# A change to a kernel

A Trainium2 kernel in raw Bass. Each change is traced through the code before it is run; then its result is given, and at the end why.

## The inputs

From the reference program:

~~~python
D_MODEL = 1024
BATCH = 1
SEQ = 512
DEPTH = 1
RET_HEADS = 4
RET_DK = 128
RET_DV = 128
RET_WIDTH = RET_HEADS * RET_DV
RET_CHUNK = 128
ROPE_BASE = 10000.0
DIFF_HEADS = 4
DIFF_DK = 64
DIFF_DV = 128
DIFF_WIDTH = DIFF_HEADS * DIFF_DV
Q_BLOCK = 128
MIX_WIDTH = RET_WIDTH + DIFF_WIDTH
COL_SIZES = (RET_HEADS * RET_DK, RET_HEADS * RET_DK, RET_WIDTH, RET_WIDTH,
             DIFF_HEADS * 2 * DIFF_DK, DIFF_HEADS * 2 * DIFF_DK, DIFF_WIDTH)
IN_COLS = sum(COL_SIZES)
COL_SPLITS = tuple(int(s) for s in np.cumsum(COL_SIZES)[:-1])
PEER_HEADS = 8
PEER_N_KEYS = 128
PEER_N_EXPERTS = PEER_N_KEYS * PEER_N_KEYS
PEER_D_QUERY = 256
PEER_D_HALF = PEER_D_QUERY // 2
PEER_TOPK = 16
PEER_TOKEN_CHUNK = 128
DEEPNORM_ALPHA = (2.0 * DEPTH) ** 0.25
DEEPNORM_BETA = (8.0 * DEPTH) ** -0.25
LN_EPS = 1e-5
kernel_name = "hymba_retnet_diffattn_peer_deepnorm"
_drawn_inputs = setup_inputs
def setup_inputs(seed: int = 0) -> dict:
    key = jax.random.key(seed)
    ks = jax.random.split(key, 24)
    nrm = lambda k, shape, s: jax.random.normal(k, shape, jnp.float32) * s
    L = DEPTH
    beta = DEEPNORM_BETA
    col_scale = jnp.concatenate([
        jnp.full((COL_SIZES[0] + COL_SIZES[1],), 1.0),
        jnp.full((COL_SIZES[2],), beta),
        jnp.full((COL_SIZES[3] + COL_SIZES[4] + COL_SIZES[5],), 1.0),
        jnp.full((COL_SIZES[6],), beta),
    ]).astype(jnp.float32)
    w_in = nrm(ks[1], (L, D_MODEL, IN_COLS), D_MODEL ** -0.5) * col_scale
    return {
        "x": nrm(ks[0], (BATCH, SEQ, D_MODEL), 1.0),
        "w_in": w_in,
        "ret_gn_g": 1.0 + nrm(ks[2], (L, RET_WIDTH), 0.02),
        "ret_gn_b": nrm(ks[3], (L, RET_WIDTH), 0.02),
        "diff_lambda_q1": nrm(ks[4], (L, DIFF_DK), 0.1),
        "diff_lambda_k1": nrm(ks[5], (L, DIFF_DK), 0.1),
        "diff_lambda_q2": nrm(ks[6], (L, DIFF_DK), 0.1),
        "diff_lambda_k2": nrm(ks[7], (L, DIFF_DK), 0.1),
        "diff_subln_g": 1.0 + nrm(ks[8], (L, DIFF_WIDTH), 0.02),
        "w_out": nrm(ks[9], (L, MIX_WIDTH, D_MODEL), MIX_WIDTH ** -0.5 * beta),
        "ln1_g": 1.0 + nrm(ks[10], (L, D_MODEL), 0.02),
        "ln1_b": nrm(ks[11], (L, D_MODEL), 0.02),
        "peer_w_query": nrm(ks[12], (L, D_MODEL, PEER_HEADS * PEER_D_QUERY), D_MODEL ** -0.5),
        "peer_sub_keys": nrm(ks[13], (L, PEER_HEADS, 2, PEER_N_KEYS, PEER_D_HALF), PEER_D_HALF ** -0.5),
        "peer_u": nrm(ks[14], (L, PEER_N_EXPERTS, D_MODEL), D_MODEL ** -0.5),
        "peer_v": nrm(ks[15], (L, PEER_N_EXPERTS, D_MODEL), beta),
        "ln2_g": 1.0 + nrm(ks[16], (L, D_MODEL), 0.02),
        "ln2_b": nrm(ks[17], (L, D_MODEL), 0.02),
    }
def setup_inputs(seed=0):
    import zlib
    import numpy as np
    out = dict(_drawn_inputs(seed))
    spreads = {}
    factors = {'ret_gn_g': 3.17, 'ret_gn_b': 3.066, 'diff_subln_g': 2.763, 'ln2_g': 2.856, 'ln2_b': 2.874}
    for name, (base, spread) in spreads.items():
        noise = np.random.default_rng([zlib.crc32(name.encode()), seed]).standard_normal(out[name].shape)
        drawn = base * np.exp(spread * noise) if base else spread * noise
        out[name] = __import__('jax').numpy.asarray(drawn.astype(out[name].dtype))
    for name, factor in factors.items():
        out[name] = (out[name] * factor).astype(out[name].dtype)
    return out
~~~

## The kernel

This version passes the check below. Parts that the changes do not touch are left out, as marked.

~~~python
import concourse.bass as bass
from concourse import mybir
from contextlib import ExitStack
fp32 = mybir.dt.float32
i32 = mybir.dt.int32
u32 = mybir.dt.uint32
ALU = mybir.AluOpType
ACT = mybir.ActivationFunctionType
AX = mybir.AxisListType
P = 128
S = 512
D = 1024
KD = D // P
NB = S // P
H = 4
HW = 512
DK = 64
HC = 16
PH = 8
TOPK = 16
E = PH * TOPK
ALPHA = 2.0 ** 0.25
LAMBDA_INIT = 0.8 - 0.6
EPS = 1e-5
LOWEST = -3.0e38
MASKED = -1.0e30
WAVES = [[0], [1, 2, 3]]
NW = 2
NW0 = 4
RING = 16
HALF = 4
HALVES = E // HALF
FIRST_V = 20
PE_GROUPS = list(range(12))
DVE_GROUPS = [j for j in range(HALVES) if j not in PE_GROUPS]
A_QUAD, B_QUAD, C_QUAD, D_QUAD = range(4)
WHERE = {}
# ... lines 38 to 43 left out
LATER = "V0 U20 V1 U21 V2 U22 V3 U23 V4 U24 U25 V5 U26 U27 V6 U28 U29 U30 V7 U31 V8 V12 V9 V13 V14 V15 V16 V10 V17 V18 V11"
ROWS = ([("U", k) for k in range(FIRST_V)] + [(row[0], int(row[1:])) for row in LATER.split()]
        + [("V", k) for k in range(19, HALVES)])
AT = {row: p for p, row in enumerate(ROWS)}
WIDE_FROM = FIRST_V
QUAD_AT = [WHERE[row] for row in ROWS]
NF = (NB - 1) * E
NS = 18
EARLY, LATE = 6, 14
FG = 4
ND = 6
QUARTER = E // 4
RQ, RK, RV, RG, DQ, DKK, DV = range(7)
WIN, WOUT, WQ = 7, 2, 4
PER_WAVE = WIN + WOUT + WQ
ORDER = [[RQ, DQ, DKK, RK, RV, RG, DV], [RQ, RK, RV, RG, DQ, DKK, DV]]
PIECES = 4
W_SLOTS = [0, 1, 2, 3, 0, 1, 2, 0, 1, 2, 0, 1, 0] + [3] + [i % NW for i in range(1, PER_WAVE)]
def proj_fills():
    out = []
    for w, blocks in enumerate(WAVES):
        for g in ORDER[w]:
            if g in (DQ, DKK):
                out += [(w, g, h, "act") for h in (range(H) if w else [None])]
            else:
                out += [(w, g, b, "dve" if g in (RQ, RK, RG) else "act") for b in blocks]
    return out
FILLS = proj_fills()
N0 = len([f for f in FILLS if f[0] == 0])
AHEAD = range(N0, N0 + len(WAVES[1]))
TURN_AFTER = {1: 0, 4: 1} | {AHEAD.stop + i: 2 + i for i in range(2 * len(AHEAD))}
def takes(n, who):
    return sum(f[3] == who for f in FILLS[:n])
def rots(n):
    return sum(f[1] in (RQ, RK) for f in FILLS[:n])
def gates(n):
    return sum(f[1] == RG for f in FILLS[:n])
def fill_of(w, g):
    return [n for n, f in enumerate(FILLS) if f[:2] == (w, g)][-1]
WEIGH_AT = [None, (2, 1), (3, 1)]
OUT, TURN, ROW = "out", "turn", "row"
BESIDE = {1: [[(ROW, 0)], [(ROW, 1)], [(ROW, 2)], [(ROW, 3)], [(ROW, 4)]],
          2: [[(OUT, 0)], [(OUT, 1)], [(ROW, 5)], [(TURN, 1), (ROW, 6)], [(ROW, 7)]],
          3: [[(OUT, 0)], [(OUT, 1)], [(ROW, 8)], [(TURN, 2), (ROW, 9)], [(ROW, 10)]]}
BEFORE_QUERY = 11
BESIDE_HEAD = {1: 5, 2: 5, 3: 4}
AFTER_NORM = {1: 4, 2: 3, 3: 11}
def tiles_before(b):
    return b * (b + 1) // 2
def ring_slots(p):
    return range(QUAD_AT[p] * HALF, (QUAD_AT[p] + 1) * HALF)
def used(p):
    return QUAD_AT[:p + 1].count(QUAD_AT[p])
def landed(p):
    return 16 * used(p)
def uses_of(quad):
    return QUAD_AT.count(quad)
WEIGH = [(0, 2), (2, 3), (3, 4)]
def weighed_by(j):
    return [n for n, (lo, hi) in enumerate(WEIGH) if lo <= j * HALF // QUARTER < hi][0] + 1
def slot_of(table, e):
    p = AT[table, e // HALF]
    return ring_slots(p)[e % HALF], used(p)
def build(nc, x, xT, w_in, ret_gn_g, ret_gn_b, lq1, lk1, lq2, lk2, subln_g, w_out, ln1_g, ln1_b,
          w_query, keysT, uv, ln2_g, ln2_b, decay, rope, ident_in, mask_in, decay_far, out):
    ctx = ExitStack()
    with ctx:
        def sb(name, shape, dt=fp32):
            return ctx.enter_context(nc.sbuf_tensor(name, shape, dt))
        def sem(name):
            return ctx.enter_context(nc.semaphore(name))
        arena = sb("arena", [P, NS * 2 * D])
        fused = [arena[:, i * 2 * D:(i + 1) * 2 * D] for i in range(NS)]
        def part(at, n, pattern=None, **sizes):
            piece = arena[:, at:at + n]
            return piece.rearrange(pattern, **sizes) if pattern else piece
        K = 2 * D
# ... lines 121 to 124 left out
        dqT = part(3 * K, 1536, "p (h t) -> p h t", h=H)
        swish = part(3 * K + 1536, 1536, "p (i n) -> p i n", i=3)
        work = part(3 * K + 3072, D)
        dec = part(5 * K, D, "p (c n) -> p c n", c=2)
        gn = part(5 * K + D, 1536, "p (i n) -> p i n", i=3)
        attn = part(6 * K + 512, 1536)
        keys = part(7 * K, K, "p (c n) -> p c n", c=HC)
        wt = part(8 * K, 4 * K, "p (i k n) -> p i k n", i=NW, k=KD)
        first_T = part(12 * K, D, "p (k t) -> p k t", k=KD)
        rest_T = part(12 * K + D, 3 * D, "p (k t) -> p k t", k=KD)
        wts = ([wt[:, i, :, :] for i in range(NW)]
               + [part((14 + 2 * i) * K, 2 * K, "p (k n) -> p k n", k=KD) for i in range(NW0 - NW)])
        probs = attn[:, 0:2 * HW].rearrange("p (c n) -> p c n", c=2)
        aT = attn[:, 2 * HW:3 * HW]
        qq = attn[:, :].rearrange("p (i t) -> p i t", i=4)
        sT = wide[:, :].rearrange("p (j n) -> p j n", j=NB)
        mixT = wide[:, 0:D].rearrange("p (k t) -> p k t", k=KD)
        xs = sb("xs", [P, NB, D])
        kT = sb("kT", [P, H, S])
        rv = sb("rv", [P, NB, HW])
        kT_flat = kT[:].rearrange("p h n -> p (h n)")
        rv_flat = rv[:].rearrange("p b n -> p (b n)")
        ring = ([part(14 * K + r * D, D) for r in range(8)]
                + [kT_flat[:, 0:D], kT_flat[:, D:2 * D], rv_flat[:, 0:D], rv_flat[:, D:2 * D]]
                + [part(2 * K, D), part(2 * K + D, D), part(5 * K, D), part(D, D)])
        dkT = sb("dkT", [P, H, S])
        lng = sb("lng", [P, 2, D])
        ident = sb("ident", [P, P])
        mask = sb("mask", [P, P])
        best_v = sb("best_v", [P, 4, TOPK])
        best_i = sb("best_i", [P, 4, TOPK], u32)
        cand = sb("cand", [P, 2 * TOPK * TOPK])
        top_v = sb("top_v", [P, 2, TOPK])
        top_p = sb("top_p", [P, 2 * TOPK], u32)
        half_f = sb("half_f", [P, 4, TOPK])
        pos_u = sb("pos_u", [P, 2, 2 * TOPK], u32)
        pos_f = sb("pos_f", [P, 2, 2 * TOPK])
        sel = sb("sel", [P, 2, 2 * TOPK])
        iota_i = sb("iota_i", [P, TOPK], i32)
        iota_f = sb("iota_f", [P, TOPK])
        idx = sb("idx", [P, NB * E], i32)
        gate = sb("gate", [P, NB * E])
        fdiag = sb("fdiag", [P, ND, P])
        hid = sb("hid", [P, NB * E])
        st = sb("st", [P, 4, 6])
        mv = sb("mv", [P, 4, 2])
        rstd = sb("rstd", [P, 4])
        lnr = sb("lnr", [P, 2 * NB])
        root = sb("root", [P, 2, 4])
        smax = sb("smax", [P, 2 * H])
        nmax = sb("nmax", [P, 2 * H])
        zsum = sb("zsum", [P, 2 * H])
        rz = sb("rz", [P, 2 * H])
        ssq = sb("ssq", [P, 4])
        lam_in = sb("lam_in", [P, 4, DK])
        lam = sb("lam", [P, 4])
        gsum = sb("gsum", [P, PH])
        scores = {0: wide[:], 1: rv[:].rearrange("p b n -> p (b n)"), 2: kT[:].rearrange("p h n -> p (h n)"),
                  3: dkT[:].rearrange("p h n -> p (h n)")}
        W = ctx.enter_context(nc.psum_tensor("W", [P, 4, HW], fp32))
        X = ctx.enter_context(nc.psum_tensor("X", [P, D], fp32))
        ACC = ctx.enter_context(nc.psum_tensor("ACC", [P, D], fp32))
        def act_T(ks, lo, hi):
            return first_T[:, ks, lo:hi] if lo < P else rest_T[:, ks, lo - P:hi - P]
        X_BANKS = [X[:, half * HW:(half + 1) * HW] for half in range(2)]
        ACC2 = W[:, 2:4, :].rearrange("p a n -> p (a n)")
        def fill_bank(n):
            if n in AHEAD:
                i = n - AHEAD.start
                return ACC[:, i * HW:(i + 1) * HW] if i < 2 else X_BANKS[i - 2]
            return W[:, n % 3, :]
        def sum_of(b):
            return ACC2 if b % 2 else ACC[:]
        def out_banks(ph):
            return [W[:, 2 * ph + half, :] for half in range(2)]
# ... lines 200 to 215 left out
        rot_turned = sem("rot_turned")
# ... lines 217 to 237 left out
        scores_stored = sem("scores_stored")
# ... lines 239 to 262 left out
        dve_step = sem("dve_step")
        iota_ready = sem("iota_ready")
        block = ctx.enter_context(nc.Block())
        def wslot(w, i):
            n = w * PER_WAVE + i
            slot = W_SLOTS[n]
            return slot, 16 * sum(W_SLOTS[m] == slot for m in range(1, n + 1))
        @block.sync
        def _(sp):
            def wait_used(w, i):
                if i < WIN:
                    sp.wait_ge(proj_ready, fill_of(w, ORDER[w][i]) + 1)
                elif i < WIN + WOUT:
                    sp.wait_ge(mixer_ready, 2 * WAVES[w][-1] + i - WIN + 1)
                else:
                    s = i - WIN - WOUT
                    sp.wait_ge(query_ready, (4 + 4 * (s + 1)) if w else s + 1)
# ... lines 280 to 303 left out
            sp.dma_start(rp[:], rope.rearrange("p (c b n) -> p c b n", c=2, b=NB)).then_inc(rope_landed, 16)
            sp.dma_start(ident[:], ident_in).then_inc(rope_landed, 16)
            load_w(0, 2)
            sp.dma_start(mask[:], mask_in).then_inc(tabs_landed, 16)
            for i, v in enumerate((lq1, lk1, lq2, lk2)):
                sp.dma_start(lam_in[:, i, :], v.partition_broadcast(P)).then_inc(lam_landed, 16)
            load_w(0, 3)
            sp.dma_start(dec[:], decay).then_inc(tabs_landed, 16)
# ... lines 312 to 338 left out
        def _(pool):
            nc.gpsimd.iota(iota_i[:], pattern=[[1, TOPK]], base=0, channel_multiplier=0).then_inc(iota_ready, 1)
            rows = uv.rearrange("e (c d) -> (e c) d", c=2)
            pool.wait_ge(mixer_ready, 2)
            pool.wait_ge(query_ready, 1)
            early = {("V", 25): (0, 3), ("V", 28): (3, EARLY)}
            def pairs(lo, hi):
                for n in range(lo, hi):
                    pair(n)
# ... lines 348 to 384 left out
            pairs(EARLY, NF)
        @block.tensor
        def _(pe):
            fill = [0]
            def add_rows(j, lo=0, hi=HALF):
                p = AT["V", j]
                at = PE_GROUPS.index(j) * HALF
                for m, r in list(enumerate(ring_slots(p)))[lo:hi]:
# ... lines 393 to 397 left out
                    for half in range(2):
                        last = nc.tensor.matmul(
                            ACC[:, half * HW:(half + 1) * HW], fdiag[:, i % ND, :], ring[r][:, half * HW:(half + 1) * HW],
                            start=i == 0, stop=i == len(PE_GROUPS) * HALF - 1)
                    last.then_inc(slot_used[r], 1)
            def add_pairs(b):
                if b > 1:
                    pe.wait_ge(sum_read, b - 1)
                for n in range((b - 1) * E, b * E):
                    first, last_one = n % E == 0, n % E == E - 1
                    pe.wait_ge(pair_diag_ready, n + 1)
                    for half in range(2):
                        last = nc.tensor.matmul(
                            sum_of(b)[:, half * HW:(half + 1) * HW], fdiag[:, n % ND, :],
                            fused[n % NS][:, D + half * HW:D + (half + 1) * HW], start=first, stop=last_one)
                    last.then_inc(pairs_summed, 1)
            def turn(n):
                pe.wait_ge(rot_ready, n + 1)
                if n:
                    pe.wait_ge(rot_taken, n)
                for h in range(H):
                    last = nc.tensor.transpose(W[:, 3, h * P:(h + 1) * P], work[:, h * P:(h + 1) * P], ident[:])
                last.then_inc(rot_turned, 1)
            def fill_psum(w, g, part, blocks, midway=None, at=KD // 2):
                toks = slice(blocks[0] * P, (blocks[-1] + 1) * P)
                n_tok = len(blocks) * P
                i = ORDER[w].index(g)
                slot, count = wslot(w, i)
                n = fill[0]
                assert FILLS[n][:3] == (w, g, part)
                if w or i:
                    pe.wait_ge(w_landed[slot], count)
                if n in AHEAD:
                    if n - AHEAD.start == 2:
                        pe.wait_ge(out_read, 1)
                elif n >= 3 and n - 3 not in AHEAD:
                    who = FILLS[n - 3][3]
                    pe.wait_ge(proj_taken_act if who == "act" else proj_taken_dve, takes(n - 2, who))
                bank = fill_bank(n)
                if g not in (DQ, DKK):
                    for k in range(KD):
                        if n == 0 and k % (KD // PIECES) == 0:
                            pe.wait_ge(first_landed[k // (KD // PIECES)], 16)
                        if k == at and midway:
                            midway()
                        last = nc.tensor.matmul(bank, act_T(k, part * P, (part + 1) * P),
                                                wts[slot][:, k, :], start=(k == 0), stop=(k == KD - 1))
                else:
                    for h in (range(H) if part is None else [part]):
                        at = h * P if part is None else 0
                        for k in range(KD):
                            last = nc.tensor.matmul(bank[:, at:at + n_tok], wts[slot][:, k, h * P:(h + 1) * P],
                                                    act_T(k, toks.start, toks.stop), start=(k == 0), stop=(k == KD - 1))
                last.then_inc(proj_ready, 1)
                fill[0] += 1
                if n in TURN_AFTER:
                    if n == 1:
                        pe.wait_ge(rope_landed, 32)
                    turn(TURN_AFTER[n])
# ... lines 457 to 469 left out
            def turn_retained_0():
                turn_half_0(0)
            def mix_0():
                pe.wait_ge(proj_taken_act, takes(fill_of(0, RV) + 1, "act"))
                retention_mix(0)
            def diff_scores_0():
                pe.wait_ge(proj_taken_act, takes(fill_of(0, DKK) + 1, "act"))
                for h in range(H):
                    for c in range(2):
                        last = nc.tensor.matmul(X[:, c * HW + h * P:c * HW + (h + 1) * P],
                                                dqT[c * DK:(c + 1) * DK, h, 0:P],
                                                dkT[c * DK:(c + 1) * DK, h, 0:P], start=True, stop=True)
                last.then_inc(diff_scored, H)
            def turn_probs_0():
                pe.wait_ge(a_ready, H)
                for h in range(H):
                    last = nc.tensor.transpose(ACC[:, HW + h * P:HW + (h + 1) * P], probs[:, 0, h * P:(h + 1) * P], ident[:])
                last.then_inc(a_turned, H)
            def diff_mix_0():
                pe.wait_ge(a_taken, H)
                pe.wait_ge(proj_taken_dve, takes(fill_of(0, RG) + 1, "dve"))
                pe.wait_ge(proj_taken_act, takes(fill_of(0, DV) + 1, "act"))
                for h in range(H):
                    last = nc.tensor.matmul(W[:, 2, h * P:(h + 1) * P], aT[:, h * P:(h + 1) * P],
                                            dv[:, 0, h * P:(h + 1) * P], start=True, stop=True)
                last.then_inc(diff_mixed, 1)
            def turn_half_0(half):
                pe.wait_ge(mix_ready if half else ret_gated, 1)
                src = work[:, HW:2 * HW] if half else swish[:, 0, :]
                for k in range(4):
                    last = nc.tensor.transpose(W[:, 1 - half, k * P:(k + 1) * P], src[:, k * P:(k + 1) * P], ident[:])
                last.then_inc(mix_turned, 1)
            def out_0():
                def part(half, ks, taken):
                    pe.wait_ge(mix_taken, taken)
                    slot, count = wslot(0, WIN + half)
                    pe.wait_ge(w_landed[slot], count)
                    for k in ks:
                        last = nc.tensor.matmul(X_BANKS[half], mixT[:, k, :], wts[slot][:, k, :],
                                                start=(k == 0), stop=(k == KD - 1))
                    return last
# ... lines 511 to 515 left out
            def project_1():
                blocks = WAVES[1]
                for g in ORDER[1][1:]:
                    for part in (range(H) if g in (DQ, DKK) else blocks):
                        n = fill[0]
                        fill_psum(1, g, part, blocks)
                        if g in (DQ, DKK, DV):
                            retention_step(n - fills_before_diff)
            RETENTION = [(1, (0, 1)), (1, None), (2, (0, 1)), (2, (2,)), (2, None), (3, (0, 1)), (3, (2, 3)), (3, None)]
            fills_before_diff = fill_of(1, RG) + 1
            def retention_step(t):
                if t == 0:
                    pe.wait_ge(rot_taken, rots(len(FILLS)))
                    pe.wait_ge(proj_taken_act, takes(fills_before_diff, "act"))
                if 0 < t <= len(RETENTION):
                    b, keys_of = RETENTION[t - 1]
                    if keys_of is None:
                        retention_mix(b)
                    else:
                        for jb in keys_of:
                            retention_score(b, jb)
            def retention_score(b, jb):
                q = b - (b > 0)
                n = tiles_before(b) + jb
                if n > 2:
                    pe.wait_ge(ret_decayed, n - 1)
                for h in range(H):
                    bank = ACC[:, jb % 2 * HW:(jb % 2 + 1) * HW]
                    last = nc.tensor.matmul(bank[:, h * P:(h + 1) * P], kT[:, h, jb * P:(jb + 1) * P],
                                            qT[:, h, q * P:(q + 1) * P], start=True, stop=True)
                last.then_inc(ret_scored, 1)
            def retention_mix(b):
                pe.wait_ge(ret_decayed, tiles_before(b + 1))
                if b > 1:
                    pe.wait_ge(ret_normed, b)
                for h in range(H):
                    for jb in range(b + 1):
                        last = nc.tensor.matmul(W[:, 3, h * P:(h + 1) * P], sT[:, jb, h * P:(h + 1) * P],
                                                rv[:, jb, h * P:(h + 1) * P], start=(jb == 0), stop=(jb == b))
                last.then_inc(ret_mixed, 1)
# ... lines 556 to 603 left out
            def turn_mixed(b):
                pe.wait_ge(mix_ready, b + 1)
                for half in range(2):
                    for k in range(4):
                        src = swish[:, b - 1, :] if half == 0 else work[:, HW:2 * HW]
                        last = nc.tensor.transpose(W[:, half, k * P:(k + 1) * P], src[:, k * P:(k + 1) * P], ident[:])
                    last.then_inc(mix_turned, 1)
            def out_part(b, half, lo, hi):
                if lo == 0:
                    pe.wait_ge(mix_taken, 2 * (b + 1))
                    if b > 1:
                        pe.wait_ge(x1_taken, 2 * b)
                    slot, count = wslot(1, WIN + half)
                    pe.wait_ge(w_landed[slot], count)
                for k in range(lo, hi):
                    last = nc.tensor.matmul(X_BANKS[half], mixT[:, k, :], wts[slot_of_out(half)][:, k, :],
                                            start=(k == 0), stop=(k == KD - 1))
                if hi == KD:
                    last.then_inc(mixer_ready, 1)
            def slot_of_out(half):
                return wslot(1, WIN + half)[0]
            def turn_x1(b, banks):
                pe.wait_ge(x1_ready, b + 1)
                for half in range(2):
                    for k in range(4):
                        c = 4 * half + k
                        last = nc.tensor.transpose(banks[half][:, k * P:(k + 1) * P],
                                                   xs[:, b, c * P:(c + 1) * P], ident[:])
                    last.then_inc(x1_turned, 1)
# ... lines 633 to 684 left out
        def _(act):
            fill = [0]
            def take_rotated(w):
                n = rotated[0]
                f = [f for f in FILLS if f[1] in (RQ, RK)][n]
                act.wait_ge(rot_turned, n + 1)
                b = f[2]
                q = b - WAVES[w][0]
                dst = qT[:, :, q * P:(q + 1) * P] if f[1] == RQ else kT[:, :, b * P:(b + 1) * P]
                nc.scalar.activation(dst, W[:, 3, :].rearrange("p (h t) -> p h t", h=H), ACT.Copy).then_inc(rot_taken, 1)
                rotated[0] += 1
            rotated = [0]
            def take_fill(w, blocks):
# ... lines 698 to 702 left out
                if g == RG:
# ... lines 704 to 707 left out
                    else:
                        act.wait_ge(rot_ready, rots(n))
                        act.wait_ge(proj_taken_dve, takes(n, "dve"))
                        dst = work[:, HW:2 * HW]
# ... lines 712 to 748 left out
            def take_half_0(half):
                act.wait_ge(mix_turned, half + 1)
                nc.scalar.activation(mixT[:, 4 * half:4 * half + 4, :],
                                     W[:, 1 - half, :].rearrange("p (k t) -> p k t", k=4), ACT.Copy).then_inc(mix_taken, 1)
            def project_1():
                for f in FILLS[fill[0]:]:
                    if fill[0] == len(FILLS) - 1:
                        gelu_0(0)
                    take_fill(1, WAVES[1])
            def diagonals(j):
                at = PE_GROUPS.index(j) * HALF
                act.wait_ge(weights_ready, weighed_by(j))
                for m in range(HALF):
                    i, e = at + m, j * HALF + m
                    if i >= ND:
                        r, count = slot_of("V", PE_GROUPS[(i - ND) // HALF] * HALF + (i - ND) % HALF)
                        act.wait_ge(slot_used[r], count)
                    nc.scalar.activation(fdiag[:, i % ND, :], ident[:], ACT.Copy,
                                         scale=gate[:, e:e + 1]).then_inc(diag_ready, 1)
# ... lines 768 to 792 left out
            def squares(b):
                act.wait_ge(diff_mixed, b + 1)
                for h in range(H):
                    last = nc.scalar.activation(probs[:, 1, h * P:(h + 1) * P], W[:, 2, h * P:(h + 1) * P], ACT.Square,
                                                accum_out=ssq[:, h:h + 1])
                last.then_inc(squares_ready, 1)
            def take_mixed(b):
                for half in range(2):
                    act.wait_ge(mix_turned, 2 * b + half + 1)
                    nc.scalar.activation(mixT[:, 4 * half:4 * half + 4, :],
                                         W[:, half, :].rearrange("p (k t) -> p k t", k=4),
                                         ACT.Copy).then_inc(mix_taken, 1)
            def take_x1(b, banks):
                for half in range(2):
                    act.wait_ge(x1_turned, 2 * b + half + 1)
                    nc.scalar.activation(act_T(slice(4 * half, 4 * half + 4), b * P, (b + 1) * P),
                                         banks[half].rearrange("p (k t) -> p k t", k=4),
                                         ACT.Copy).then_inc(x1_taken, 1)
# ... lines 811 to 834 left out
            def gelu_0(call):
                lo, hi = WEIGH[call]
                cols = slice(lo * QUARTER, hi * QUARTER)
                act.wait_ge(experts_ready, hi)
                nc.scalar.activation(gate[:, cols], gate[:, cols], ACT.Exp).then_inc(gate_exp_ready, 1)
                r, count = slot_of("U", hi * QUARTER - 1)
                act.wait_ge(slot_used[r], count)
                nc.scalar.activation(hid[:, cols], hid[:, cols], ACT.Gelu).then_inc(gelu_ready, 1)
            def gate_exp(q):
                cols = slice(q * QUARTER, (q + 1) * QUARTER)
                act.wait_ge(experts_ready, q + 1)
                nc.scalar.activation(gate[:, cols], gate[:, cols], ACT.Exp).then_inc(pair_gate_ready, 1)
# ... lines 847 to 875 left out
        def _(dve):
            steps = [0]
            def link(ins):
                steps[0] += 1
                ins.then_inc(dve_step, 1)
                dve.wait_ge(dve_step, steps[0])
            def links(made):
                for ins in made:
                    steps[0] += 1
                    ins.then_inc(dve_step, 1)
                dve.wait_ge(dve_step, steps[0])
            TT = nc.vector.tensor_tensor
            TS = nc.vector.tensor_scalar
            STT = nc.vector.scalar_tensor_tensor
            def dot(e):
                if e == 0:
                    dve.wait_ge(x1_ready, 1)
                p = AT["U", e // HALF]
                r = ring_slots(p)[e % HALF]
                dve.wait_ge(row_landed[r], landed(p))
                STT(out=ring[r], in0=ring[r], scalar=1.0, in1=xs[:, 0, :], op0=ALU.mult, op1=ALU.mult,
                    accum_out=hid[:, e:e + 1]).then_inc(slot_used[r], 1)
            def weighed_sum(i):
                e = DVE_GROUPS[i // HALF] * HALF + i % HALF
                p = AT["V", e // HALF]
                r = ring_slots(p)[e % HALF]
                dve.wait_ge(row_landed[r], landed(p))
                if i:
                    before, count = slot_of("V", DVE_GROUPS[(i - 1) // HALF] * HALF + (i - 1) % HALF)
                    dve.wait_ge(slot_used[before], count)
                STT(out=xs[:, 0, :], in0=ring[r], scalar=gate[:, e:e + 1], in1=xs[:, 0, :],
                    op0=ALU.mult, op1=ALU.add).then_inc(slot_used[r], 1)
            def pair_dot(n):
                b = 1 + n // E
                slot = n % NS
                dve.wait_ge(pair_landed[slot], 16 * (n // NS + 1))
                STT(out=fused[slot][:, 0:D], in0=fused[slot][:, 0:D], scalar=1.0, in1=xs[:, b, :], op0=ALU.mult,
                    op1=ALU.mult, accum_out=hid[:, E + n:E + n + 1]).then_inc(pair_dotted, 1)
            def weigh(g):
                cols = slice(E + g * FG, E + (g + 1) * FG)
                dve.wait_ge(pair_gelu_ready, g + 1)
                TT(out=gate[:, cols], in0=gate[:, cols], in1=hid[:, cols], op=ALU.mult).then_inc(pair_weighed, 1)
            def gate_norm(q):
                dve.wait_ge(pair_gate_ready, q - 3)
                g = gate[:, q * QUARTER:(q + 1) * QUARTER].rearrange("p (h k) -> p h k", h=2)
                link(nc.vector.reduce_sum(gsum[:, 0:2], g, AX.X))
                link(nc.vector.reciprocal(gsum[:, 0:2], gsum[:, 0:2]))
                link(TT(out=g, in0=g, in1=gsum[:, 0:2].unsqueeze(2).to_broadcast([P, 2, TOPK]), op=ALU.mult))
            def weights(call):
# ... lines 925 to 933 left out
                dve.wait_ge(gelu_ready, calls)
                TT(out=gate[:, cols], in0=gate[:, cols], in1=hid[:, cols], op=ALU.mult).then_inc(weights_ready, 1)
                dve.wait_ge(weights_ready, calls)
            def residual(b):
                r, count = slot_of("U", E - 1)
                dve.wait_ge(slot_used[r], count)
                link(TS(xs[:, b, :], xs[:, b, :], ALPHA, None, ALU.mult))
            def inverse_root(v, n):
                y, t = root[:, 0, 0:n], root[:, 1, 0:n]
                link(TS(t.bitcast(i32), v.bitcast(i32), 1, None, ALU.arith_shift_right))
                link(TS(y.bitcast(i32), t.bitcast(i32), -1.0, float(0x5F3759DF), ALU.mult, ALU.add))
                for step in range(3):
                    link(STT(out=t, in0=y, scalar=-0.5, in1=y, op0=ALU.mult, op1=ALU.mult))
                    link(TT(out=t, in0=t, in1=v, op=ALU.mult))
                    link(STT(out=v if step == 2 else y, in0=t, scalar=1.5, in1=y, op0=ALU.add, op1=ALU.mult))
            def normalise(b, src, gain_bias, col):
                links([nc.vector.bn_stats(st[:, half, :], src[:, half * HW:(half + 1) * HW]) for half in range(2)])
                link(nc.vector.bn_aggr(mv[:, 0, :], st[:, 0:2, :].rearrange("p a b -> p (a b)")))
                link(TS(lnr[:, col:col + 1], mv[:, 0, 1:2], EPS, None, ALU.add))
                inverse_root(lnr[:, col:col + 1], 1)
                link(STT(out=xs[:, b, :], in0=src, scalar=mv[:, 0, 0:1], in1=gain_bias[:, 0, :], op0=ALU.subtract,
                         op1=ALU.mult))
                return STT(out=xs[:, b, :], in0=xs[:, b, :], scalar=lnr[:, col:col + 1], in1=gain_bias[:, 1, :], op0=ALU.mult,
                           op1=ALU.add)
            def join_sums(b):
                if b == 0:
                    for r, count in (slot_of("V", DVE_GROUPS[-1] * HALF + HALF - 1),
                                     slot_of("V", PE_GROUPS[-1] * HALF + HALF - 1)):
                        dve.wait_ge(slot_used[r], count)
                    TT(out=xs[:, b, :], in0=xs[:, b, :], in1=sum_of(b), op=ALU.add).then_inc(sum_read, 1)
                else:
                    dve.wait_ge(pairs_summed, b * E)
                    STT(out=xs[:, b, :], in0=xs[:, b, :], scalar=ALPHA, in1=sum_of(b), op0=ALU.mult,
                        op1=ALU.add).then_inc(sum_read, 1)
                dve.wait_ge(sum_read, b + 1)
            def finish(b):
                dve.wait_ge(ln2_landed, 32)
                normalise(b, xs[:, b, :], lng, NB + b).then_inc(block_done, 1)
            def rotary(n):
                b = FILLS[n][2]
                src = fill_bank(n).rearrange("p (h n) -> p h n", h=H)
                a = work[:, 0:HW].rearrange("p (h n) -> p h n", h=H)
                t = work[:, HW:2 * HW].rearrange("p (h n) -> p h n", h=H)
                cos = rp[:, 0, b, :].unsqueeze(1).to_broadcast([P, H, 64])
                sin = rp[:, 1, b, :].unsqueeze(1).to_broadcast([P, H, 64])
                dve.wait_ge(proj_ready, n + 1)
                if rots(n):
                    dve.wait_ge(rot_turned, rots(n))
                links([TT(out=a[:, :, 0:64], in0=src[:, :, 0:64], in1=cos, op=ALU.mult),
                       TT(out=a[:, :, 64:P], in0=src[:, :, 64:P], in1=cos, op=ALU.mult),
                       TT(out=t[:, :, 0:64], in0=src[:, :, 64:P], in1=sin, op=ALU.mult)])
                TT(out=t[:, :, 64:P], in0=src[:, :, 0:64], in1=sin, op=ALU.mult).then_inc(proj_taken_dve, 1)
                dve.wait_ge(proj_taken_dve, takes(n + 1, "dve"))
                link(TT(out=a[:, :, 0:64], in0=a[:, :, 0:64], in1=t[:, :, 0:64], op=ALU.subtract))
                TT(out=a[:, :, 64:P], in0=a[:, :, 64:P], in1=t[:, :, 64:P], op=ALU.add).then_inc(rot_ready, 1)
            def swish_gate(n):
                w, b = FILLS[n][0], FILLS[n][2]
                dve.wait_ge(tanh_ready, gates(n) + 1)
                STT(out=swish[:, b - WAVES[w][0], :], in0=work[:, HW:2 * HW] if w else probs[:, 0, :], scalar=1.0,
                    in1=W[:, n % 3, :], op0=ALU.add, op1=ALU.mult).then_inc(proj_taken_dve, 1)
            def fills_of(w, g):
                return [n for n, f in enumerate(FILLS) if f[0] == w and f[1] == g]
            def decay_scores(b, jb):
                off = b - jb
                dve.wait_ge(ret_scored, tiles_before(b) + jb + 1)
                src = ACC[:, jb % 2 * HW:(jb % 2 + 1) * HW]
                if off < 2:
                    TT(out=sT[:, jb, :], in0=src, in1=dec[:, off, :], op=ALU.mult).then_inc(ret_decayed, 1)
                else:
                    for h in range(H):
                        ins = STT(out=sT[:, jb, h * P:(h + 1) * P], in0=src[:, h * P:(h + 1) * P],
                                  scalar=decay_far[h] ** (off - 1), in1=dec[:, 1, h * P:(h + 1) * P],
                                  op0=ALU.mult, op1=ALU.mult)
                    ins.then_inc(ret_decayed, 1)
            def retention_norm(b):
                R = W[:, 3, :]
# ... lines 1010 to 1012 left out
                links([nc.vector.bn_aggr(mv[:, h, :], st[:, h, :]) for h in range(H)])
                link(TS(rstd[:], mv[:, :, 1], EPS, None, ALU.add))
                inverse_root(rstd[:], H)
                for h in range(H):
                    ins = TS(work[:, h * P:(h + 1) * P], R[:, h * P:(h + 1) * P], mv[:, h, 0:1], rstd[:, h:h + 1],
                             ALU.subtract, ALU.mult)
                    if h == H - 1:
# ... lines 1020 to 1025 left out
            def softmax_max(b, h):
                keys_n = (b + 1) * P
                dve.wait_ge(diff_scored, H * b + h + 1)
                link(TT(out=W[:, 0:2, b * P:keys_n], in0=W[:, 0:2, b * P:keys_n],
                        in1=mask[:].unsqueeze(1).to_broadcast([P, 2, P]), op=ALU.add))
                link(nc.vector.reduce_max(smax[:, 0:2], W[:, 0:2, 0:keys_n], AX.X))
                TS(nmax[:, 0:2], smax[:, 0:2], -DK ** -0.5, None, ALU.mult).then_inc(max_ready, 1)
            def softmax_join(b, h):
                keys_n = (b + 1) * P
                dve.wait_ge(exps_ready, H * b + h + 1)
                link(nc.vector.reciprocal(rz[:, 0:2], zsum[:, 0:2]))
                link(TS(rz[:, 1:2], rz[:, 1:2], lam[:, 0:1], None, ALU.mult))
                link(TS(probs[:, 1, 0:keys_n], probs[:, 1, 0:keys_n], rz[:, 1:2], None, ALU.mult))
                STT(out=probs[:, 0, 0:keys_n], in0=probs[:, 0, 0:keys_n], scalar=rz[:, 0:1], in1=probs[:, 1, 0:keys_n],
                    op0=ALU.mult, op1=ALU.add).then_inc(a_ready, 1)
            def softmax_max_0():
                dve.wait_ge(diff_scored, H)
                tiles = X[:].rearrange("p (i t) -> p i t", i=2 * H)
                link(TT(out=tiles, in0=tiles, in1=mask[:].unsqueeze(1).to_broadcast([P, 2 * H, P]), op=ALU.add))
                link(nc.vector.reduce_max(smax[:], tiles, AX.X))
                TS(nmax[:], smax[:], -DK ** -0.5, None, ALU.mult).then_inc(max_ready, H)
            def softmax_join_0():
                dve.wait_ge(exps_ready, H)
                link(nc.vector.reciprocal(rz[:], zsum[:]))
                link(TS(rz[:, H:2 * H], rz[:, H:2 * H], lam[:, 0:1], None, ALU.mult))
                both = probs.rearrange("p c (h t) -> p c h t", h=H)
                scale = rz[:].rearrange("p (c h) -> p c h", c=2)
                links([TT(out=both[:, c], in0=both[:, c], in1=scale[:, c, :].unsqueeze(2).to_broadcast([P, H, P]),
                          op=ALU.mult) for c in range(2)])
                TT(out=probs[:, 0, :], in0=probs[:, 0, :], in1=probs[:, 1, :], op=ALU.add).then_inc(a_ready, H)
            def diff_norm(b):
                dve.wait_ge(squares_ready, b + 1)
                if b:
                    dve.wait_ge(mix_turned, 2 * b)
                link(TS(rstd[:], ssq[:], 1.0 / P, EPS, ALU.mult, ALU.add))
                inverse_root(rstd[:], H)
                for h in range(H):
                    ins = STT(out=work[:, HW + h * P:HW + (h + 1) * P], in0=W[:, 2, h * P:(h + 1) * P],
                              scalar=rstd[:, h:h + 1], in1=gn[:, 2, h * P:(h + 1) * P], op0=ALU.mult, op1=ALU.mult)
                ins.then_inc(mix_ready, 1)
            def ln1(b):
                if b == 1:
                    dve.wait_ge(x_rest_landed, 16)
                dve.wait_ge(mixer_ready, 2 * (b + 1))
                STT(out=xs[:, b, :], in0=xs[:, b, :], scalar=ALPHA, in1=X[:], op0=ALU.mult,
                    op1=ALU.add).then_inc(out_read, 1)
                dve.wait_ge(out_read, b + 1)
                normalise(b, xs[:, b, :], lng, b).then_inc(x1_ready, 1)
            def retrieve(b, s):
                best_keys(b, s)
                best_pairs()
                best_experts(b, s)
            def best_keys(b, s):
                dve.wait_ge(scores_stored, 4 + 3 * s + b if b else s + 1)
                sc = [scores[b][:, s * HW + i * P:s * HW + (i + 1) * P] for i in range(4)]
                left = [cand[:, i * P:(i + 1) * P] for i in range(4)]
                links([nc.vector.max(best_v[:, i, 0:8], sc[i]) for i in range(4)])
                links([nc.vector.match_replace(left[i], best_v[:, i, 0:8], sc[i], LOWEST) for i in range(4)])
                links([nc.vector.max_index(best_i[:, i, 0:8], best_v[:, i, 0:8], sc[i]) for i in range(4)]
                      + [nc.vector.max(best_v[:, i, 8:16], left[i]) for i in range(4)])
                links([nc.vector.max_index(best_i[:, i, 8:16], best_v[:, i, 8:16], left[i]) for i in range(4)])
            def best_pairs():
                v = best_v[:].rearrange("p (h c) k -> p h c k", c=2)
                link(TT(out=cand[:].rearrange("p (h a b) -> p h a b", h=2, a=TOPK),
                        in0=v[:, :, 0, :].unsqueeze(3).to_broadcast([P, 2, TOPK, TOPK]),
                        in1=v[:, :, 1, :].unsqueeze(2).to_broadcast([P, 2, TOPK, TOPK]), op=ALU.add))
                c = [cand[:, h * 256:(h + 1) * 256] for h in range(2)]
                tp = [top_p[:, h * TOPK:(h + 1) * TOPK] for h in range(2)]
                links([nc.vector.max(top_v[:, h, 0:8], c[h]) for h in range(2)])
                links([nc.vector.max_index(tp[h][:, 0:8], top_v[:, h, 0:8], c[h]) for h in range(2)])
                links([nc.vector.match_replace(c[h], top_v[:, h, 0:8], c[h], LOWEST) for h in range(2)])
                links([nc.vector.max(top_v[:, h, 8:16], c[h]) for h in range(2)])
                links([nc.vector.max_index(tp[h][:, 8:16], top_v[:, h, 8:16], c[h]) for h in range(2)])
            def best_experts(b, s):
                at = b * E + s * QUARTER
                link(nc.vector.tensor_copy(half_f[:], best_i[:]))
                i_f = half_f[:].rearrange("p (h c) k -> p h c k", c=2)
                onehot = cand[:].rearrange("p (e a) -> p e a", a=TOPK)
                pick = cand[:].rearrange("p (h k a) -> p h k a", h=2, k=TOPK)
                n = 2 * TOPK
                halves = ((ALU.logical_shift_right, 4), (ALU.bitwise_and, 15))
                links([TS(pos_u[:, c, :], top_p[:], arg, None, op) for c, (op, arg) in enumerate(halves)])
                link(nc.vector.tensor_copy(pos_f[:], pos_u[:]))
                for c in range(2):
                    link(TT(out=onehot, in0=pos_f[:, c, :].unsqueeze(2).to_broadcast([P, n, TOPK]),
                            in1=iota_f[:].unsqueeze(1).to_broadcast([P, n, TOPK]), op=ALU.is_equal))
                    link(TT(out=pick, in0=pick, in1=i_f[:, :, c, :].unsqueeze(2).to_broadcast([P, 2, TOPK, TOPK]),
                            op=ALU.mult))
                    link(nc.vector.reduce_sum(sel[:, c, :], onehot, AX.X))
                link(TT(out=gate[:, at:at + n].rearrange("p (h k) -> p h k", h=2), in0=top_v[:],
                        in1=top_v[:, :, 0:1].to_broadcast([P, 2, TOPK]), op=ALU.subtract))
                if b == 0:
                    link(TS(sel[:, 1, :], sel[:, 1, :], 2.0, None, ALU.mult))
                STT(out=idx[:, at:at + n], in0=sel[:, 0, :], scalar=float(P if b else 2 * P), in1=sel[:, 1, :],
                    op0=ALU.mult, op1=ALU.add).then_inc(experts_ready, 1)
            dve.wait_ge(iota_ready, 1)
            link(nc.vector.tensor_copy(iota_f[:], iota_i[:]))
            dve.wait_ge(rope_landed, 32)
            rotary(fills_of(0, RQ)[0])
            dve.wait_ge(lam_landed, 64)
            lam_v = lam_in[:].rearrange("p (a b) n -> p a b n", b=2)
            link(TT(out=lam_v[:, :, 0, :], in0=lam_v[:, :, 0, :], in1=lam_v[:, :, 1, :], op=ALU.mult))
            nc.vector.reduce_sum(lam[:, 0:2], lam_v[:, :, 0, :], AX.X).then_inc(lam_dots_ready, 1)
            dve.wait_ge(tabs_landed, 5 * 16)
            link(TS(gn[:, 0:2, :], gn[:, 0:2, :], 0.5, None, ALU.mult))
# ... lines 1131 to 1133 left out
            dve.wait_ge(lam_exp_ready, 1)
            link(TT(out=lam[:, 1:2], in0=lam[:, 3:4], in1=lam[:, 2:3], op=ALU.subtract))
            link(TS(lam[:, 0:1], lam[:, 1:2], -LAMBDA_INIT, None, ALU.add))
            softmax_join_0()
            decay_scores(0, 0)
            retention_norm(0)
            swish_gate(fills_of(0, RG)[0])
            dve.wait_ge(proj_taken_dve, takes(fill_of(0, RG) + 1, "dve"))
            TT(out=swish[:, 0, :], in0=work[:, 0:HW], in1=swish[:, 0, :], op=ALU.mult).then_inc(ret_gated, 1)
            diff_norm(0)
            dve.wait_ge(x_landed, 16)
# ... lines 1145 to 1147 left out
            def rows(n):
                for k in range(taken[0], taken[0] + n):
                    if k < E:
                        dot(k)
                    else:
                        weighed_sum(k - E)
                taken[0] += n
            retrieve(0, 0)
            retrieve(0, 1)
            for i, n in enumerate(fills_of(1, RQ) + fills_of(1, RK) + fills_of(1, RG)):
# ... lines 1158 to 1163 left out
                if i in (5, 6):
                    retrieve(0, i - 3)
            dve.wait_ge(rot_turned, rots(len(FILLS)))
            rows(HALF)
            for b in range(1, NB):
# ... lines 1169 to 1239 left out
INPUTS = ["x", "xT", "w_in", "ret_gn_g", "ret_gn_b", "diff_lambda_q1", "diff_lambda_k1", "diff_lambda_q2",
          "diff_lambda_k2", "diff_subln_g", "w_out", "ln1_g", "ln1_b", "peer_w_query", "keysT", "uv",
          "ln2_g", "ln2_b", "decay", "rope", "ident_in", "mask_in"]
def kernel(**inputs):
# ... lines 1244 to 1257 left out
    for name in INPUTS:
        a = np.ascontiguousarray(given[name])
        arrays[name] = a
        aps.append(nc.dram_tensor(name, a.shape, mybir.dt.from_np(a.dtype), kind="ExternalInput").ap())
    out = nc.dram_tensor("out", (S, D), fp32, kind="ExternalOutput").ap()
# ... lines 1263 to 1266 left out
~~~

## The check

Each version is built for the chip and then run in the instruction-level simulator with its race detector on. The run must end, and the outputs must be finite and agree with the reference within bounds. A version can fail by a data race, a semaphore race, a deadlock, NaN or inf, wrong values, a read of memory that it has not written, or a refusal by the build. The simulator fills memory that was never written with NaN and refuses most reads of bytes that still belong to an earlier tile.

## Change 1, to the kernel above

~~~diff
--- before.py
+++ after.py
@@ -135,6 +135,7 @@
         wts = ([wt[:, i, :, :] for i in range(NW)]
                + [part((14 + 2 * i) * K, 2 * K, "p (k n) -> p k n", k=KD) for i in range(NW0 - NW)])
         probs = attn[:, 0:2 * HW].rearrange("p (c n) -> p c n", c=2)
+        rot_buf = [work, work] + [work, attn[:, 0:2 * HW]] * len(WAVES[1])
         aT = attn[:, 2 * HW:3 * HW]
         qq = attn[:, :].rearrange("p (i t) -> p i t", i=4)
         sT = wide[:, :].rearrange("p (j n) -> p j n", j=NB)
@@ -153,12 +154,10 @@
         mask = sb("mask", [P, P])
         best_v = sb("best_v", [P, 4, TOPK])
         best_i = sb("best_i", [P, 4, TOPK], u32)
-        cand = sb("cand", [P, 2 * TOPK * TOPK])
+        cand = sb("cand", [P, 4 * TOPK * TOPK])
         top_v = sb("top_v", [P, 2, TOPK])
         top_p = sb("top_p", [P, 2 * TOPK], u32)
-        half_f = sb("half_f", [P, 4, TOPK])
         pos_u = sb("pos_u", [P, 2, 2 * TOPK], u32)
-        pos_f = sb("pos_f", [P, 2, 2 * TOPK])
         sel = sb("sel", [P, 2, 2 * TOPK])
         iota_i = sb("iota_i", [P, TOPK], i32)
         iota_f = sb("iota_f", [P, TOPK])
@@ -176,7 +175,7 @@
         zsum = sb("zsum", [P, 2 * H])
         rz = sb("rz", [P, 2 * H])
         ssq = sb("ssq", [P, 4])
-        lam_in = sb("lam_in", [P, 4, DK])
+        lam_in = swish[:, 1, 0:4 * DK].rearrange("p (i n) -> p i n", i=4)
         lam = sb("lam", [P, 4])
         gsum = sb("gsum", [P, PH])
         scores = {0: wide[:], 1: rv[:].rearrange("p b n -> p (b n)"), 2: kT[:].rearrange("p h n -> p (h n)"),
@@ -416,7 +415,7 @@
                 if n:
                     pe.wait_ge(rot_taken, n)
                 for h in range(H):
-                    last = nc.tensor.transpose(W[:, 3, h * P:(h + 1) * P], work[:, h * P:(h + 1) * P], ident[:])
+                    last = nc.tensor.transpose(W[:, 3, h * P:(h + 1) * P], rot_buf[n][:, h * P:(h + 1) * P], ident[:])
                 last.then_inc(rot_turned, 1)
             def fill_psum(w, g, part, blocks, midway=None, at=KD // 2):
                 toks = slice(blocks[0] * P, (blocks[-1] + 1) * P)
@@ -972,13 +971,14 @@
             def rotary(n):
                 b = FILLS[n][2]
                 src = fill_bank(n).rearrange("p (h n) -> p h n", h=H)
-                a = work[:, 0:HW].rearrange("p (h n) -> p h n", h=H)
-                t = work[:, HW:2 * HW].rearrange("p (h n) -> p h n", h=H)
+                m = rots(n)
+                a = rot_buf[m][:, 0:HW].rearrange("p (h n) -> p h n", h=H)
+                t = rot_buf[m][:, HW:2 * HW].rearrange("p (h n) -> p h n", h=H)
                 cos = rp[:, 0, b, :].unsqueeze(1).to_broadcast([P, H, 64])
                 sin = rp[:, 1, b, :].unsqueeze(1).to_broadcast([P, H, 64])
                 dve.wait_ge(proj_ready, n + 1)
-                if rots(n):
-                    dve.wait_ge(rot_turned, rots(n))
+                if m:
+                    dve.wait_ge(rot_turned, m if m < 3 else m - 1)
                 links([TT(out=a[:, :, 0:64], in0=src[:, :, 0:64], in1=cos, op=ALU.mult),
                        TT(out=a[:, :, 64:P], in0=src[:, :, 64:P], in1=cos, op=ALU.mult),
                        TT(out=t[:, :, 0:64], in0=src[:, :, 64:P], in1=sin, op=ALU.mult)])
@@ -1077,7 +1077,7 @@
                 best_experts(b, s)
             def best_keys(b, s):
                 dve.wait_ge(scores_stored, 4 + 3 * s + b if b else s + 1)
-                sc = [scores[b][:, s * HW + i * P:s * HW + (i + 1) * P] for i in range(4)]
+                sc = [scores[b][:, s * HW + i * P:s * HW + (i + 1) * P] for i in (0, 2, 1, 3)]
                 left = [cand[:, i * P:(i + 1) * P] for i in range(4)]
                 links([nc.vector.max(best_v[:, i, 0:8], sc[i]) for i in range(4)])
                 links([nc.vector.match_replace(left[i], best_v[:, i, 0:8], sc[i], LOWEST) for i in range(4)])
@@ -1085,10 +1085,10 @@
                       + [nc.vector.max(best_v[:, i, 8:16], left[i]) for i in range(4)])
                 links([nc.vector.max_index(best_i[:, i, 8:16], best_v[:, i, 8:16], left[i]) for i in range(4)])
             def best_pairs():
-                v = best_v[:].rearrange("p (h c) k -> p h c k", c=2)
-                link(TT(out=cand[:].rearrange("p (h a b) -> p h a b", h=2, a=TOPK),
-                        in0=v[:, :, 0, :].unsqueeze(3).to_broadcast([P, 2, TOPK, TOPK]),
-                        in1=v[:, :, 1, :].unsqueeze(2).to_broadcast([P, 2, TOPK, TOPK]), op=ALU.add))
+                v = best_v[:].rearrange("p (c h) k -> p c h k", c=2)
+                link(TT(out=cand[:, 0:2 * TOPK * TOPK].rearrange("p (h a b) -> p h a b", h=2, a=TOPK),
+                        in0=v[:, 0, :, :].unsqueeze(3).to_broadcast([P, 2, TOPK, TOPK]),
+                        in1=v[:, 1, :, :].unsqueeze(2).to_broadcast([P, 2, TOPK, TOPK]), op=ALU.add))
                 c = [cand[:, h * 256:(h + 1) * 256] for h in range(2)]
                 tp = [top_p[:, h * TOPK:(h + 1) * TOPK] for h in range(2)]
                 links([nc.vector.max(top_v[:, h, 0:8], c[h]) for h in range(2)])
@@ -1098,20 +1098,15 @@
                 links([nc.vector.max_index(tp[h][:, 8:16], top_v[:, h, 8:16], c[h]) for h in range(2)])
             def best_experts(b, s):
                 at = b * E + s * QUARTER
-                link(nc.vector.tensor_copy(half_f[:], best_i[:]))
-                i_f = half_f[:].rearrange("p (h c) k -> p h c k", c=2)
-                onehot = cand[:].rearrange("p (e a) -> p e a", a=TOPK)
-                pick = cand[:].rearrange("p (h k a) -> p h k a", h=2, k=TOPK)
                 n = 2 * TOPK
                 halves = ((ALU.logical_shift_right, 4), (ALU.bitwise_and, 15))
                 links([TS(pos_u[:, c, :], top_p[:], arg, None, op) for c, (op, arg) in enumerate(halves)])
-                link(nc.vector.tensor_copy(pos_f[:], pos_u[:]))
-                for c in range(2):
-                    link(TT(out=onehot, in0=pos_f[:, c, :].unsqueeze(2).to_broadcast([P, n, TOPK]),
-                            in1=iota_f[:].unsqueeze(1).to_broadcast([P, n, TOPK]), op=ALU.is_equal))
-                    link(TT(out=pick, in0=pick, in1=i_f[:, :, c, :].unsqueeze(2).to_broadcast([P, 2, TOPK, TOPK]),
-                            op=ALU.mult))
-                    link(nc.vector.reduce_sum(sel[:, c, :], onehot, AX.X))
+                onehot = cand[:].rearrange("p (e a) -> p e a", a=TOPK)
+                pick = cand[:].rearrange("p (i k a) -> p i k a", i=4, k=TOPK)
+                link(TT(out=onehot, in0=pos_u[:].rearrange("p c e -> p (c e)").unsqueeze(2).to_broadcast([P, 2 * n, TOPK]),
+                        in1=iota_f[:].unsqueeze(1).to_broadcast([P, 2 * n, TOPK]), op=ALU.is_equal))
+                link(TT(out=pick, in0=pick, in1=best_i[:].unsqueeze(2).to_broadcast([P, 4, TOPK, TOPK]), op=ALU.mult))
+                link(nc.vector.reduce_sum(sel[:].rearrange("p c e -> p (c e)"), onehot, AX.X))
                 link(TT(out=gate[:, at:at + n].rearrange("p (h k) -> p h k", h=2), in0=top_v[:],
                         in1=top_v[:, :, 0:1].to_broadcast([P, 2, TOPK]), op=ALU.subtract))
                 if b == 0:
~~~

### Trace

1. The hunks in order:
- `rot_buf` is new: a list over `work` and `attn[:, 0:2 * HW]`.
- `cand` grows to 1024 columns; `half_f` and `pos_f` go.
- `lam_in` moves into `swish[:, 1, 0:256]`.
- `turn` reads `rot_buf[n]`.
- `rotary` writes `rot_buf[m]`; its `rot_turned` wait becomes `m if m < 3 else m - 1`.
- `best_keys` takes its score columns in order 0, 2, 1, 3.
- `best_pairs` views `best_v` as `(c h)` and writes `cand[:, 0:512]`.
- `best_experts` merges the two half passes into one over 64 by 16 and reads `pos_u` and `best_i` directly.

2. Space, in bytes per partition.
- `arena` is 147456, `xs` 16384, and `kT`, `rv`, `dkT`, `lng` 8192 each: 196608.
- `ident` and `mask` give 197632; `best_v` and `best_i` 198144; `cand` at 4096 gives 202240.
- `top_v` and `top_p` add 256, `pos_u` and `sel` 512, the iotas 128: 203136.
- `idx`, `gate`, `hid` add 6144 and `fdiag` 3072: 212352.
- The small tiles are `st` 96, `mv` 32, `rstd` 16, `lnr` 32, `root` 32, four of 32, `ssq` 16, `lam` 16, `gsum` 32: 400, or 448 if each is rounded to 32.
- The total is 212752 to 212800. The Trainium skill's SBUF page gives about 208 KiB usable, 212992. It fits, with little left. The net growth is 2048 - 256 - 256 - 1024 = 512.

3. Does `lam_in` collide with anything? `swish` starts at 3K + 1536, so `swish[:, 1]` starts at 4K. `dqT` ends at 3K + 1536 and `work` starts at 3K + 3072. The weight slots start at 8K and 14K. In wave 0 `swish_gate` writes index `b - 0 = 0` only. Index 1 is first written for block 2 of wave 1, by DVE. Before that DVE passes `lam_exp_ready`, after the reduce that increments `lam_dots_ready`. The DMAs fill the bytes under the same name, and `dve.wait_ge(lam_landed, 64)` precedes the read. The gathers into `fused[4]` share these bytes, but that slot lies over the mixer's `swish` and `work`, whose uses outlast the lambda inputs. The move is ordered.

4. Index layout. `sc` in order 0, 2, 1, 3 gives row i of `best_v` as (c, h): h0c0, h1c0, h0c1, h1c1. `v[:, 0]` is both heads' first half and `v[:, 1]` the second, as the old view had them. `pos_u` flattened is (c, e) with e = (h, k), 64 rows. `pick` views the same 64 rows as i = (c h), k. `best_i[:].unsqueeze(2)` is [P, 4, 1, 16], broadcast over k, so row (c, h, k) meets `best_i` of (c, h). The sum lands in `sel` as (c, e), which the last lines read. The values agree.

5. Are the mixed operands legal? `pos_u` and `best_i` are u32 beside fp32. The Vector page says integer operands are converted to fp32 and are exact below 2^24; these values are at most 127. `is_equal` and `mult` run on them as streams. Three free dims at most are used. Each removed copy was a linked step, and each new instruction is linked. `pos_u` is waited for by the `links` before the compare. `top_p` is settled by the last `links` in `best_pairs`. The final reads of `cand` there are also complete before `onehot` overwrites it.

6. Rotation buffers. The list has 8 entries: work, work, work, attn, work, attn, work, attn. FILLS has 2 rotations in wave 0 and 6 in wave 1, so n runs 0 to 7.
- m = 1 waits for 1 and m = 2 for 2, as before.
- m = 3 writes attn and waits for 2; turn 2 may still read `work`, a different buffer.
- m = 4 writes `work` and waits for 3, so turn 2 has read it.
- m = 5 waits for 4: turn 3 has read attn.
- m = 7 waits for 6: turn 5 has read attn.
`turn(n)` waits `rot_ready >= n + 1`, raised in order by DVE, and `rot_taken >= n` for bank `W[:, 3]`. No cycle appears: turn n needs rotary n, and rotary n needs turn n - 2, or turn n - 1 for n of 1 and 2.

7. Who else uses `attn[:, 0:1024]` in wave 0? The `probs` halves do. `turn_probs_0` reads half 0, and `squares(0)` writes half 1. DVE's `diff_norm(0)` waits `squares_ready`, and `swish_gate` is DVE's own read of half 0. `squares(0)` waits for `diff_mixed`, so PE's earlier transposes are not in question. All precede m = 3 in the DVE order.

8. `qq` also views `attn`. Could wave 0's queries be live at m = 3? DVE reaches rotation 3 after `retrieve(0, 0)` and `retrieve(0, 1)`, hence with `scores_stored >= 2`. `retrieve(0, 2)` and `retrieve(0, 3)` come at i = 5 and 6. Rotation 3 waits `proj_ready` of fill `AHEAD.start + 1`, whose bank is ACC. The explicit `pe.wait_ge(out_read, 1)` on the third such fill puts it behind `ln1(0)`'s read of X. The old wait `rot_turned >= 3` needed a turn emitted after fill `AHEAD.stop`, in `project_1`; the new wait of 2 does not. So if queries 2 and 3 of block 0 are staged in `attn[:, 0:1024]`, no printed wait covers them. The body of `query`, its ACT reader and the six lines inside the DVE loop are left out, so neither the staging place nor an extra wait can be read. The suspicion stays open.

9. From m = 4 on, `rot_turned >= 3` puts DVE behind `project_1`'s first fill, so the exposure is rotation 3 alone.

10. Later uses. The wave 1 tanh writes `work[:, HW:]` after `rot_ready >= rots(n)`, that is 8, so every rotary has finished with `work`. PE's pending reads take columns 0 to 511 of it. `retention_step(0)` waits `rot_taken` for all 8, before the retention results that go to `work[:, 0:HW]`. DVE waits `rot_turned >= 8` before the b loop, so `softmax_max` and thus any write of `probs` for blocks 1 to 3 follow turn 7's read of attn.

11. Weighing. Layout, dtypes, space and the two-buffer rotation close. The riskiest new access is rotation 3's write of `attn[:, 0:1024]`. Its reuse by rotation 5 is closed by `dve.wait_ge(rot_turned, m if m < 3 else m - 1)`, but its order against block 0's last two queries rests on unprinted lines. If it fails, a data race there is the likely form. The printed lines show no certain fault, so the forecast leans to a pass.

Verdict before the run: it passes the check (chance of passing: 60 in 100).

### Result

The version failed with a data race.

~~~text
RaceCondition: Single-core race (core 0)
WRITE(arena) without proper synchronization with prior op READ(arena) which is PE instruction #297, but this WRITE is only synchronized with PE instructions through #264.
Prior Instruction I-3051 :  PE Matmult wait:S[scores_stored]>=1 out=[dt.float32@W_set:[[2048, 128], [1, 128]]] in=[dt.float32@arena_set+15360:[[36864, 128], [1, 128]], dt.float32@arena_set+12800:[[36864, 128], [1, 128]]] start_tensor_calc=True stop_tensor_calc=True tile_size=(128, 128) tile_position=(0, 0) 
Current Instruction I-7025 : DVE TensorTensor wait:S[rot_turned]>=2 out=[dt.float32@arena_set+12800:[[36864, 128], [128, 4], [1, 64]]] in=[dt.float32@ACC_set+512:[[1024, 128], [128, 4], [1, 64]], dt.float32@arena_set+5760:[[36864, 128], [0, 4], [1, 64]]] op=AluOpType.mult  update:S[dve_step]++1
~~~

## Trying a fix

Step 8 found it: rotation 3's DVE write at `arena+12800` is `attn`, behind `rot_turned>=2`. PE #297 still reads `qq[:, 0]` there, with `keys` column 8 at 15360, so query 2; DVE covers PE only through #264. Rotation 3 must wait for turn 2.

~~~diff
--- before.py
+++ after.py
@@ -979,5 +979,5 @@
                 dve.wait_ge(proj_ready, n + 1)
                 if m:
-                    dve.wait_ge(rot_turned, m if m < 3 else m - 1)
+                    dve.wait_ge(rot_turned, m if m < 4 else m - 1)
                 links([TT(out=a[:, :, 0:64], in0=src[:, :, 0:64], in1=cos, op=ALU.mult),
                        TT(out=a[:, :, 64:P], in0=src[:, :, 64:P], in1=cos, op=ALU.mult),
~~~

Rotation 3 again waits for turn 2, which follows fill 10 in `project_1`, likely after both remaining queries of block 0. The kernel before the change had this very wait, so it adds no cycle; rotations 4 to 7 keep their two buffers and space is unchanged. What remains is a query 3 emitted after turn 2, or a second race that the first one hid; both look unlikely. Chance of passing: 88 in 100.

The patched version passed the check.

The run confirms that `m < 4` gives every rotation an ordering the race detector accepts; it was not run on a chip. That turn 2 follows both remaining queries is a guess at left-out lines. The patch cures the fault, with some order to spare: rotation 3 gives up its overlap with turn 2. "must wait for turn 2" is too strong: any wait behind the reads of both remaining groups would give the order, provided that it closes no cycle. `scores_stored` at 4 is a candidate (not run); the lines that would rule out a cycle are left out.

## Why change 1 failed

The rule that decides the case is in the message: a write needs an ordering after every earlier read of the same bytes. The Trainium skill's overview calls unsynchronised access by independent engines a real hazard. `retrieve(0, 0)` and `retrieve(0, 1)` prove two stored groups, not the third group's reads. Before the change `rotary` wrote only `work`, so DVE never wrote `qq` here. A chip could therefore score group 2 with rotated values (not run).

The trace in hindsight. Step 8 reached the place and then let it go: "neither the staging place nor an extra wait can be read. The suspicion stays open." It is true that the body of `query` is left out. But the printed view puts `qq` in `attn`, as the step's own first sentence says, and the message then shows PE reading those bytes for the third group. `retrieve(0, i - 3)` at `i in (5, 6)` comes after rotation 3, so DVE has not yet waited for groups 2 and 3, and the printed waits of `rotary`, `proj_ready` 9 and `rot_turned` 2, name neither group's reads. An extra wait in an unseen line was left as a possibility without support.

Step 11 then called this "no certain fault" and leaned to a pass, although a new writer of shared bytes needs an ordering against every old reader. Step 7 looked at `attn` through `probs` and left `qq` to step 8's open suspicion.

Step 8 had also named the wait that the change removed, `rot_turned >= 3`. Putting it back for rotation 3 alone made the patched version pass, which agrees with step 9's narrowing. The buffer waits in step 6 hold.

To carry over. When a double buffer is placed in a region that other names view, list every view of those bytes and require that the new write is ordered, directly or through other waits, after the last earlier read or write of those bytes by each user; completed earlier groups do not cover a later one.
